# Per-head RMS norm statistics: sum of squares moved from an fp32 ones-matmul to a split float32r pair

A Trainium2 kernel in raw Bass, reviewed for correctness before it was run.

## The reference

~~~python
import jax, jax.numpy as jnp
from jax import lax
import numpy as np
D_MODEL = 2048
BATCH = 1
SEQ = 512
DEPTH = 1
PLE_DIM = 256
D_FF = 4 * D_MODEL
MIX_WIDTH = D_MODEL
HG_WIDTH = MIX_WIDTH // 2
HG_HEAD_DIM = 128
HG_HEADS = HG_WIDTH // HG_HEAD_DIM
GLA_WIDTH = MIX_WIDTH - HG_WIDTH
GLA_HEADS = 4
GLA_DV = GLA_WIDTH // GLA_HEADS
GLA_DK = GLA_DV // 2
GLA_KEY_WIDTH = GLA_HEADS * GLA_DK
GLA_GATE_RANK = 16
GLA_GATE_NORM = 16.0
CONV_WIDTH = 4
CHUNK = 64
EPS = 1e-6
SPLIT_POINTS = (
    HG_WIDTH,
    2 * HG_WIDTH,
    3 * HG_WIDTH,
    4 * HG_WIDTH,
    4 * HG_WIDTH + GLA_KEY_WIDTH,
    4 * HG_WIDTH + 2 * GLA_KEY_WIDTH,
    4 * HG_WIDTH + 2 * GLA_KEY_WIDTH + GLA_WIDTH,
    4 * HG_WIDTH + 2 * GLA_KEY_WIDTH + 2 * GLA_WIDTH,
)
IN_WIDTH = 4 * HG_WIDTH + 2 * GLA_KEY_WIDTH + 2 * GLA_WIDTH + GLA_GATE_RANK
CONV_CH = 2 * GLA_KEY_WIDTH + GLA_WIDTH
kernel_name = "hgrn2_gla_parallel_hybrid"
def rmsnorm(x, g):
    xf = x.astype(jnp.float32)
    y = xf * lax.rsqrt(jnp.mean(xf * xf, axis=-1, keepdims=True) + EPS)
    return (y * g.astype(jnp.float32)).astype(x.dtype)
def head_rmsnorm(o, g):
    B, S, H, dv = o.shape
    y = o * lax.rsqrt(jnp.mean(o * o, axis=-1, keepdims=True) + EPS)
    return (y * g.astype(jnp.float32).reshape(H, dv)).reshape(B, S, H * dv)
def causal_short_conv(x, w):
    S = x.shape[1]
    xp = jnp.pad(x, ((0, 0), (CONV_WIDTH - 1, 0), (0, 0)))
    return sum(xp[:, j:j + S] * w[j] for j in range(CONV_WIDTH))
def chunked_gated_recurrence(q, k, v, log_a):
    B, S, H, dk = q.shape
    dv = v.shape[-1]
    n = S // CHUNK
    def to_chunks(t):
        return t.astype(jnp.float32).reshape(B, n, CHUNK, H, t.shape[-1]).transpose(1, 0, 3, 2, 4)
    qc, kc, vc, ac = to_chunks(q), to_chunks(k), to_chunks(v), to_chunks(log_a)
    causal = jnp.tril(jnp.ones((CHUNK, CHUNK), dtype=bool))[:, :, None]
    def step(state, inp):
        qi, ki, vi, ai = inp
        b = jnp.cumsum(ai, axis=2)
        diff = b[:, :, :, None, :] - b[:, :, None, :, :]
        decay = jnp.exp(jnp.where(causal, diff, -jnp.inf))
        scores = jnp.einsum('bhtc,bhsc,bhtsc->bhts', qi, ki, decay)
        o_intra = jnp.einsum('bhts,bhsv->bhtv', scores, vi)
        o_inter = jnp.einsum('bhtc,bhcv->bhtv', qi * jnp.exp(b), state)
        b_last = b[:, :, -1:, :]
        k_dec = ki * jnp.exp(b_last - b)
        new_state = jnp.exp(b_last[:, :, 0, :])[..., None] * state + jnp.einsum('bhsc,bhsv->bhcv', k_dec, vi)
        return new_state, o_intra + o_inter
    state0 = jnp.zeros((B, H, dk, dv), jnp.float32)
    _, o = lax.scan(step, state0, (qc, kc, vc, ac))
    return o.transpose(1, 0, 3, 2, 4).reshape(B, S, H, dv)
def setup_inputs(seed: int = 0) -> dict:
    key = jax.random.key(seed)
    ks = jax.random.split(key, 24)
    f32 = jnp.float32
    def nrm(k, shape, scale):
        return jax.random.normal(k, shape, f32) * scale
    def gain(k, shape):
        return 1.0 + 0.02 * jax.random.normal(k, shape, f32)
    return {
        "x": nrm(ks[0], (BATCH, SEQ, D_MODEL), 1.0),
        "p": nrm(ks[1], (DEPTH, BATCH, SEQ, PLE_DIM), 1.0),
        "g_mix": gain(ks[2], (DEPTH, D_MODEL)),
        "w_in": nrm(ks[3], (DEPTH, D_MODEL, IN_WIDTH), D_MODEL ** -0.5),
        "lb_logits": nrm(ks[4], (DEPTH, HG_WIDTH), 1.0),
        "g_hg_norm": gain(ks[5], (DEPTH, HG_WIDTH)),
        "conv_w": nrm(ks[6], (DEPTH, CONV_WIDTH, CONV_CH), CONV_WIDTH ** -0.5),
        "w_gla_gate": nrm(ks[7], (DEPTH, GLA_GATE_RANK, GLA_KEY_WIDTH), GLA_GATE_RANK ** -0.5),
        "b_gla_gate": nrm(ks[8], (DEPTH, GLA_KEY_WIDTH), 0.1),
        "g_gla_norm": gain(ks[9], (DEPTH, GLA_WIDTH)),
        "w_out": nrm(ks[10], (DEPTH, MIX_WIDTH, D_MODEL), MIX_WIDTH ** -0.5),
        "g_mlp": gain(ks[11], (DEPTH, D_MODEL)),
        "w_up": nrm(ks[12], (DEPTH, D_MODEL, D_FF), D_MODEL ** -0.5),
        "w_down": nrm(ks[13], (DEPTH, D_FF, D_MODEL), D_FF ** -0.5),
        "g_ple": gain(ks[14], (DEPTH, D_MODEL)),
        "w_pg": nrm(ks[15], (DEPTH, D_MODEL, D_MODEL), D_MODEL ** -0.5),
        "w_pp": nrm(ks[16], (DEPTH, PLE_DIM, D_MODEL), PLE_DIM ** -0.5),
        "g_final": gain(ks[17], (D_MODEL,)),
    }
def reference(x, p, g_mix, w_in, lb_logits, g_hg_norm, conv_w, w_gla_gate, b_gla_gate,
              g_gla_norm, w_out, g_mlp, w_up, w_down, g_ple, w_pg, w_pp, g_final):
    f32 = jnp.float32
    B, S, _ = x.shape
    lb_cum = jnp.cumsum(jax.nn.softmax(lb_logits.astype(f32), axis=0), axis=0)
    h = x
    for l in range(DEPTH):
        u = rmsnorm(h, g_mix[l])
        z = u @ w_in[l]
        hq, hf, hi, hg, gq, gk, gv, gr, ga = jnp.split(z, SPLIT_POINTS, axis=-1)
        lb = lb_cum[l] - lb_cum[0]
        log_f = jnp.logaddexp(jnp.log(lb), jnp.log1p(-lb) + jax.nn.log_sigmoid(hf.astype(f32)))
        k_h = -jnp.expm1(log_f)
        hs = (B, S, HG_HEADS, HG_HEAD_DIM)
        o_h = chunked_gated_recurrence(hq.reshape(hs), k_h.reshape(hs), hi.reshape(hs), log_f.reshape(hs))
        y_h = head_rmsnorm(o_h, g_hg_norm[l]) * jax.nn.silu(hg.astype(f32))
        qkv = jax.nn.silu(causal_short_conv(jnp.concatenate([gq, gk, gv], axis=-1), conv_w[l]))
        cq, ck, cv = jnp.split(qkv, (GLA_KEY_WIDTH, 2 * GLA_KEY_WIDTH), axis=-1)
        log_alpha = jax.nn.log_sigmoid((ga @ w_gla_gate[l] + b_gla_gate[l]).astype(f32)) / GLA_GATE_NORM
        ks_ = (B, S, GLA_HEADS, GLA_DK)
        o_g = chunked_gated_recurrence((cq * GLA_DK ** -0.5).reshape(ks_), ck.reshape(ks_),
                                       cv.reshape(B, S, GLA_HEADS, GLA_DV), log_alpha.reshape(ks_))
        y_g = head_rmsnorm(o_g, g_gla_norm[l]) * jax.nn.silu(gr.astype(f32))
        y = jnp.concatenate([y_h, y_g], axis=-1).astype(h.dtype)
        h = h + y @ w_out[l]
        m = rmsnorm(h, g_mlp[l]) @ w_up[l]
        h = h + jnp.square(jax.nn.relu(m)) @ w_down[l]
        gate = jax.nn.sigmoid(rmsnorm(h, g_ple[l]) @ w_pg[l])
        h = h + gate * (p[l] @ w_pp[l])
    return rmsnorm(h, g_final)
_drawn_inputs = setup_inputs
def setup_inputs(seed=0):
    import zlib
    import numpy as np
    out = dict(_drawn_inputs(seed))
    spreads = {}
    factors = {'g_mix': 2.698,
     'g_hg_norm': 88.39,
     'w_gla_gate': 4.88,
     'b_gla_gate': 41.476,
     'g_gla_norm': 93.001,
     'g_mlp': 11.916,
     'g_ple': 200.0,
     'g_final': 22.337,
     'p': 8.0,
     'w_pg': 8.0,
     'w_pp': 8.0}
    for name, (base, spread) in spreads.items():
        noise = np.random.default_rng([zlib.crc32(name.encode()), seed]).standard_normal(out[name].shape)
        drawn = base * np.exp(spread * noise) if base else spread * noise
        out[name] = __import__('jax').numpy.asarray(drawn.astype(out[name].dtype))
    for name, factor in factors.items():
        out[name] = (out[name] * factor).astype(out[name].dtype)
    return out
~~~

## The kernel before

This version passed the check below.

Parts that the change does not touch are left out, as marked.

~~~python
import math
from contextlib import ExitStack
import concourse.bass as bass
from concourse import mybir
F32 = mybir.dt.float32
F32R = mybir.dt.float32r
BF16 = mybir.dt.bfloat16
U8 = mybir.dt.uint8
ALU = mybir.AluOpType
ACT = mybir.ActivationFunctionType
ds = bass.ds
P = 128
S = 512
NT = S // P
D = 2048
KT = D // P
HG_HEADS, GLA_HEADS = 8, 4
HEADS = HG_HEADS + GLA_HEADS
HG_W = HG_HEADS * P
GLA_KW = GLA_HEADS * P
GLA_W = GLA_HEADS * 2 * P
RANK = 16
IN_W = 4 * HG_W + 2 * GLA_KW + 2 * GLA_W + RANK
FF = 4 * D
PLE = 256
EPS = 1e-6
GATE_NORM = 16.0
CONV = 4
LEVELS = 7
EXP_MAX = 85.0
LN_SHIFT = 62
LN_MAX = 41.0
EARLY = 3
LAG = 8
SPLIT = 8
PARTS = 4
PART_AT = {1: (0, 0), 4: (0, 1), 6: (0, 2), 8: (1, 0), 9: (0, 3), 10: (1, 1), 12: (1, 2), 14: (1, 3)}
BEHIND = 6
FIRST_BANK = 6
AFTER = 3
ALPHA_AT = 10
LATE_AT, CROSS_AT = 4, 7
COL_Q, COL_F, COL_I, COL_G = 0, HG_W, 2 * HG_W, 3 * HG_W
COL_GQ = 4 * HG_W
COL_GK = COL_GQ + GLA_KW
COL_GV = COL_GK + GLA_KW
COL_GR = COL_GV + GLA_W
COL_CODE = IN_W - P
HG_UNITS, GLA_UNITS = 4, 6
U_HG = 0
U_CODE = U_HG + HG_UNITS * HG_HEADS
U_GLA = U_CODE + 1
U_OUT = U_GLA + GLA_UNITS * GLA_HEADS
U_MLP = U_OUT + KT
CH = 8
PAIRS = CH // 2
CHUNKS = FF // P // CH
UPS = CHUNKS * CH
U_DOWN = U_MLP + UPS
OUT_BANKS = ((1, 0, 6, 7), (2, 3, 4, 5))
OUT_QUADS = KT // 4
HALF = S // 2
GROUPS = 2 * CHUNKS
PRODUCTS = 7
HUS = 2 * PRODUCTS
GATES = GROUPS * HUS
GATE_HUS = 9
ROUNDS = ((0, (0, 1, 2, 3)), (1, (0, 1, 2, 3)), (2, (0, 1, 2, 3)), (3, (0, 1)), (3, (2, 3)))
LAST = len(ROUNDS) - 1
QUADS = (0, 8, 4, 12)
FORM_AT = (0, 1, 3, 4, 5, 2, 6)
FORM_A11, FORM_A12, FORM_SUMS = 0, 1, 3
UP_PAIRS = UPS // 2
UP_SLOTS = PRODUCTS * UP_PAIRS
TSUM_AT = (0, 1, 2, 3, 0, 1, 2, 0)
V_CONV, V_MIX, V_MLP, V_PLE, V_FINAL = 0, 64, 80, 96, 112
W_HG, W_GLA, W_LB, W_BG = 0, 8, 16, 24
N_VEC2 = 28
Y_EARLY = 2
SIG_V, SIG_A = 4, 3
POOL_STEPS = 9 + 6 * LEVELS + 4 + 1
LEVEL_AT = [(3, 0), (3, 256), (4, 0), (4, 256), (5, 0), (5, 256), (6, 0)]
# ... lines 83 to 108 left out
def build(nc, x, p, g_mix, w_in, lb_logits, g_hg_norm, conv_w, w_gla_gate, b_gla_gate, g_gla_norm,
# ... lines 110 to 118 left out
    w_pp_k = w_pp[0].rearrange("(k q) n -> q k n", q=P)
    h_dram = nc.dram_tensor("h_scratch", (4, P, 4, S), F32, kind="Internal").ap()
    forms_dram = nc.dram_tensor("forms_scratch", (CHUNKS, 2 * PRODUCTS, P, PAIRS, HALF), F32, kind="Internal").ap()
    ctx = ExitStack()
    with ctx:
        def sb(name, shape, dt=F32, stack=None):
            return (stack or ctx).enter_context(nc.sbuf_tensor(name, shape, dt))
        def sem(name):
            return ctx.enter_context(nc.semaphore(name))
        def tile(t, i):
            return t[:, ds(i, 1), :].rearrange("q o s -> q (o s)")
        region0 = -(-nc.sbuf_base // 64) * 64
        u_hi = sb("u_hi", [P, KT, S], F32R)
        u_lo = sb("u_lo", [P, KT, S], F32R)
        w_raw = sb("w_raw", [P, 2, D])
        w_hi = sb("w_hi", [P, 2, D], F32R)
        w_lo = sb("w_lo", [P, 2, D], F32R)
        ident = sb("ident", [P, P])
        ones = sb("ones", [P, P])
        vec1 = sb("vec1", [P, P])
        vec2 = sb("vec2", [P, N_VEC2])
        lb_e = sb("lb_e", [P, HG_HEADS])
        lb_r = sb("lb_r", [P, HG_HEADS])
        lb = sb("lb", [P, HG_HEADS])
        minus_one_plus_lb = sb("minus_one_plus_lb", [P, HG_HEADS])
        one_col = sb("one_col", [P, 1])
        ln_scale_col = sb("ln_scale_col", [P, 1])
        ln_shift_col = sb("ln_shift_col", [P, 1])
        x_sum = sb("x_sum", [P, NT * NT])
        x_rs = sb("x_rs", [P, 3, NT])
        rs_u = sb("rs_u", [P, S])
        reg1, reg2 = ExitStack(), ExitStack()
        region1 = nc.sbuf_base
        y = sb("y", [P, KT, S], stack=reg1)
        inverse = y[:, KT - 2, :]
        code = y[:, KT - 1, :]
        w_gate = y[:, KT - 3, :]
        x_in = y[:, :, :].rearrange("q (t c) s -> q t (c s)", t=NT)
        def mx(name, shape, dt=F32):
            return sb(name, shape, dt, reg2)
        zf = mx("zf", [P, S])
        zq = mx("zq", [P, S])
        zv = mx("zv", [P, 2, S])
        kk = mx("kk", [P, S])
        b = mx("b", [P, S])
        tmp = mx("tmp", [P, 3, S])
        kl = mx("kl", [P, 4, 256])
        kk_back = mx("kk_back", [P, NT // 2, P])
        kd_back = mx("kd_back", [P, P])
        zv_back = mx("zv_back", [P, 2, NT // 2, P])
        ql = mx("ql", [P, 4, 256])
        conv_in = mx("conv_in", [P, CONV - 1 + S])
        masks = mx("masks", [P, LEVELS, 256], U8)
        mask_diag = mx("mask_diag", [P, S], U8)
        scan_mask = mx("scan_mask", [P, S], BF16)
        zg = mx("zg", [P, 2, S])
        ez = mx("ez", [P, S])
        norm = mx("norm", [P, 3, S])
        A = mx("A", [P, NT * S])
        V = mx("V", [P, NT, 2 * P])
        decay01 = mx("decay01", [P, 1])
        w_gate_h = mx("w_gate_h", [P, P])
        x_square = zg[:, 0, :]
        x_rs_diag = norm[:, 2, :]
        rows1 = norm[:, 0, 0:P]
        rows2 = norm[:, 1, 0:P]
        mask_f = V[:, 0:2, :].rearrange("q a c -> q (a c)")
        reg2.close()
        reg1.close()
        def at(name, offset, shape, dt=F32):
            return nc.alloc_sbuf_tensor_at(name, shape, dt, offset=offset)
        h = at("h", region1 + KT * D, [P, KT, S])
        region2 = region1 + 2 * KT * D
        araw = at("araw", region2, [P, 4, S])
        ring = at("ring", region1 + 4 * D, [P, 3, D])
        sums = at("sums", region2 + 11 * D, [P, 4, HALF])
        stage = at("stage", region2 + 4 * D, [P, PRODUCTS, 2, HALF], F32R)
        tok = at("tok", region2 + 13 * D, [P, 3, NT])
        rs_neg = at("rs_neg", region2 + 13 * D + 64, [P, NT])
        rs_mlp = at("rs_mlp", region2 + 13 * D + 128, [P, 2, NT])
        forms = at("forms", region0, [P, PRODUCTS, 2, 4 * HALF], F32R)
        xs = at("xs", region0, [P, 2, 4, 2, 2, 2, HALF], F32R)
        xd = at("xd", region1, [P, 2, KT // 2, 2, HALF], F32R)
        x11 = at("x11", region1 + KT * D, [P, KT // 2, 2, HALF], F32R)
        raw2 = at("raw2", region1 + KT * D + 8 * D, [P, 2, D])
        tsum = at("tsum", region2 + 4 * D, [P, 4, 4, HALF])
        up_s3 = at("up_s3", region2 + 11 * D, [P, KT // 2, P])
        minus_a = rs_u[:, 0:HALF]
        x1 = at("x1", region1, [P, 4, S], F32R)
        x2 = at("x2", region2, [P, 12, S], F32R)
# ... lines 209 to 220 left out
        bank = [ctx.enter_context(nc.psum_tensor(f"bank{i}", [P, S], F32)) for i in range(8)]
# ... lines 222 to 239 left out
        y_lo_ready = sem("y_lo_ready")
        u_read = sem("u_read")
        xT_ps = sem("xT_ps")
        x_squared, x_stat_step, x_stat_act = sem("x_squared"), sem("x_stat_step"), sem("x_stat_act")
        diag_ready, last_squared = sem("diag_ready"), sem("last_squared")
        stat_ps = sem("stat_ps")
        decay_act, decay_step = sem("decay_act"), sem("decay_step")
        b_ready = sem("b_ready")
        sig_step, sig_act = sem("sig_step"), sem("sig_act")
        gate_zeroed, alpha_w, alpha_ps, conv_step = (
            sem("gate_zeroed"), sem("alpha_w"), sem("alpha_ps"), sem("conv_step"))
        kk_turned = sem("kk_turned")
        diff_ready, exp_ready, level_ready = sem("diff_ready"), sem("exp_ready"), sem("level_ready")
        diag_done, scores_done, cross_done, vT_done = (
            sem("diag_done"), sem("scores_done"), sem("cross_done"), sem("vT_done"))
        diag_placed, level_placed, cross_placed, v_placed = (
            sem("diag_placed"), sem("level_placed"), sem("cross_placed"), sem("v_placed"))
        decay01_ready, cross_exp, cross_ready = sem("decay01_ready"), sem("cross_exp"), sem("cross_ready")
        o_done, osq_act, osq_ready, osq_ready_hg, norm_ps = (
            sem("o_done"), sem("osq_act"), sem("osq_ready"), sem("osq_ready_hg"), sem("norm_ps"))
        norm_step, norm_act = sem("norm_step"), sem("norm_act")
        y_step, y_ready = sem("y_step"), sem("y_ready")
        a_ready, sum_step, form_hi, form_lo = sem("a_ready"), sem("sum_step"), sem("form_hi"), sem("form_lo")
        h_turned, x_raw, x_step, xs_sum = sem("h_turned"), sem("x_raw"), sem("x_step"), sem("xs_sum")
        x22_hi, x22_ready = sem("x22_hi"), sem("x22_ready")
        xd_hi, xd_ready, xs_hi, xs_ready = sem("xd_hi"), sem("xd_ready"), sem("xs_hi"), sem("xs_ready")
        h_saved = [sem(f"h_saved{i}") for i in range(3)]
        h_back = [sem(f"h_back{b}") for b in range(4)]
        up_landed = [[sem(f"up_landed{i}{u}") for u in range(2)] for i in range(2)]
        up_hi_ready, up_lo_ready, up_sum, up_done = (
            sem("up_hi_ready"), sem("up_lo_ready"), sem("up_sum"), sem("up_done"))
        up_copied, up_added, up_relu = sem("up_copied"), sem("up_added"), sem("up_relu")
        out_done, out_added, mix_squared = sem("out_done"), sem("out_added"), sem("mix_squared")
        mlp_step, mlp_act = sem("mlp_step"), sem("mlp_act")
        half_hi, half_lo, half_done, first_done, added = (
            sem("half_hi"), sem("half_lo"), sem("half_done"), sem("first_done"), sem("added"))
        w_sum, t3_ready = sem("w_sum"), sem("t3_ready")
# ... lines 277 to 598 left out
        def _(pool):
            pool.memset(ident[:], 0.0).then_inc(pool_step, 1)
            pool.wait_ge(pool_step, 1)
            pool.affine_select(out=ident[:], in_=ident[:], compare_op=ALU.not_equal, fill=1.0, base=0,
                               pattern=[[-1, P]], channel_multiplier=1).then_inc(pool_step, 1)
            pool.memset(ones[:], 1.0).then_inc(pool_step, 1)
            pool.memset(one_col[:], 1.0).then_inc(pool_step, 1)
            pool.memset(A[:], 0.0).then_inc(pool_step, 1)
# ... lines 607 to 669 left out
        def _(act):
            load_mix(act)
            act.preload_act_table_set("natural_log_exp_and_others")
            def split_hi(unit, done):
                if not isinstance(done, int) or done > 0:
                    act.wait_ge(z_done, done)
                act.wait_ge(raw_landed[unit.slot], 16 * unit.turn + 16)
                act.activation(w_hi[:, unit.slot, :], w_raw[:, unit.slot, :], ACT.Copy).then_inc(w_hi_ready, 1)
            def rms_ln_exp(buf, step, count, done, n):
                act.wait_ge(step, count)
# ... lines 680 to 688 left out
            def inverse_1_plus_exp(n, scale, src=None):
# ... lines 690 to 694 left out
                act.activation(inverse, inverse, ACT.Exp, bias=ln_shift_col[:, :], scale=-1.0).then_inc(sig_act, 1)
            def forget_gate(hd):
                n = hd.before(5, 3)
                act.wait_ge(sig_step, SIG_V * hd.sigmoid("key") + 1)
# ... lines 699 to 725 left out
            def place_cross(hd):
                act.wait_ge(cross_done, hd.H + 1)
                act.wait_ge(level_placed, LEVELS * (hd.H + 1))
                act.wait_ge(o_done, hd.H)
                act.activation(A[:, P:2 * P], bank[6][:, 2 * P:3 * P], ACT.Copy)
                act.activation(A[:, 9 * P:10 * P], bank[6][:, 3 * P:4 * P], ACT.Copy)
                act.activation(A[:, 2 * P:4 * P], bank[7][:, 0:2 * P], ACT.Copy)
                act.activation(A[:, 5 * P:7 * P], bank[7][:, 2 * P:4 * P], ACT.Copy).then_inc(cross_placed, 1)
            def place_values(hd):
                act.wait_ge(vT_done, hd.H + 1)
                for v in range(hd.vt):
                    last = act.activation(V[:, :, v * P:(v + 1) * P],
                                          bank[2 + v][:, :].rearrange("q (t c) -> q t c", c=P), ACT.Copy)
                last.then_inc(v_placed, 1)
            def output_gates(hd, between=None):
                for v in range(hd.vt):
                    silu(hd, "gate", v)
                    if v == 0 and between:
                        between()
            def square_o(hd):
                act.wait_ge(o_done, hd.H + 1)
                act.wait_ge(y_ready, hd.H)
                for v in range(hd.vt):
                    act.activation(norm[:, v, :], bank[2 + 2 * v][:, :], ACT.Square)\
                        .then_inc(osq_act if hd.gla else osq_ready_hg, 1)
            def head_norm(hd):
                rms_ln_exp((norm[:, 0, :], norm[:, 1, :]), norm_step, 5 * hd.H + 1, norm_act, 2 * hd.H)
            def iteration(hd, prev, early_y=None, next_y=None):
                def slot(j):
                    split_hi(hd.unit(j + 1), hd.unit(j).u)
                if prev:
                    slot(0)
                    place_cross(prev)
                    place_values(prev)
                    output_gates(prev, (lambda: alpha(hd)) if hd.gla else None)
                slot(1)
                if prev:
                    square_o(prev)
                else:
                    slot(2)
                if hd.gla:
                    silu(hd, "conv", 0)
                else:
                    forget_gate(hd)
                if prev:
                    slot(2)
                if prev:
                    head_norm(prev)
                if hd.gla:
                    silu(hd, "conv", 1)
                    slot(3)
                level_exps(hd, range(EARLY + 1))
                slot(hd.late - 1)
                if hd.gla:
                    silu(hd, "conv", 2)
                if early_y:
                    early_y()
                if hd.gla:
                    silu(hd, "conv", 3)
                level_exps(hd, range(EARLY + 1, LEVELS - 1))
                if hd.gla:
# ... lines 787 to 791 left out
            def part_hi(u, j):
                if u == 0 and j < PARTS - 1:
                    act.wait_ge(first_landed[j], 16)
                else:
                    act.wait_ge(raw_landed[u], 16)
                act.activation(w_hi[:, u, part_cols(j)], w_raw[:, u, part_cols(j)], ACT.Copy)\
                    .then_inc(first_hi if j < PARTS - 1 else w_hi_ready, 1)
            def square_x(n):
# ... lines 800 to 830 left out
            def split_y(tiles):
                for k in tiles:
                    act.activation(u_hi[:, k, :], y[:, k, :], ACT.Copy).then_inc(u_hi_ready, 1)
            def split_y_read(tiles):
                for k in tiles:
# ... lines 836 to 870 left out
            def x_direct_hi(i):
                r11x, r12x, r21x, r22x = blocks_of_x(i)
                act.wait_ge(x_raw, 2 * i + 1)
                if i == 0:
                    act.wait_ge(h_saved[0], 32)
                    act.wait_ge(mix_squared, 2 * NT)
                act.activation(form_up(0, i, 0), r11x, ACT.Copy).then_inc(xd_hi, 1)
                act.wait_ge(x_raw, 2 * i + 2)
                act.activation(form_up(1, i, 0), r21x, ACT.Copy).then_inc(xd_hi, 1)
            def x_last_hi(i):
                act.activation(form_up(6, i, 0), blocks_of_x(i)[3], ACT.Copy).then_inc(x22_hi, 1)
            def x_sums_hi(i):
                act.wait_ge(xs_sum, i + 1)
                act.wait_ge(z_done, U_OUT + 12 + i // 2 + 1)
                act.activation(x_sum_form(i, 0), x_sum_of(i), ACT.Copy).then_inc(xs_hi, 1)
            def up_hi(s):
                p, j = s // PRODUCTS, s % PRODUCTS
# ... lines 888 to 895 left out
                else:
                    act.wait_ge(up_sum, 4 * p + {3: 1, 4: 2, 2: 3, 6: 4}[j])
                act.activation(by_tile(hi_half(s)), source_up(p, j), ACT.Copy).then_inc(up_hi_ready, 1)
            def square_mix(q, t):
                n = NT * q + t
# ... lines 901 to 939 left out
            x_last_hi(7)
            def forms_hi(p, sums_too=True):
                a = araw[:, 2 * p % 4, :], araw[:, (2 * p + 1) % 4, :]
                act.wait_ge(a_ready, 2 * p + 2)
                if p:
                    act.wait_ge(form_stored, 16 * p)
                act.activation(stage[:, FORM_A11, 0, :], a[0][:, 0:HALF], ACT.Copy).then_inc(form_hi, 1)
                act.activation(stage[:, FORM_A12:FORM_A12 + 2, 0, :], a[1].rearrange("q (r s) -> q r s", r=2), ACT.Copy)\
                    .then_inc(form_hi, 1)
                act.wait_ge(sum_step, 3 * p + 3)
                act.activation(stage[:, FORM_SUMS:, 0, :], sums[:, :, :], ACT.Copy).then_inc(form_hi, 1)
            def copy_up(p, dst, bk, sign, kind=ACT.Copy):
                act.activation(dst, bank[bk + p % 2][:, 0:HALF], kind, scale=sign).then_inc(up_copied, 1)
            def last_copy(p):
# ... lines 954 to 993 left out
            def down_hi(G, l):
# ... lines 995 to 1011 left out
                else:
                    act.wait_ge(w22_landed, 16 * (G + 1))
                act.activation(hi_half(s), part(half_of(G, l), i), ACT.Copy).then_inc(half_hi, 1)
            for s in range(UP_SLOTS):
                p, j = s // PRODUCTS, s % PRODUCTS
# ... lines 1017 to 1063 left out
            def gate_hi(r, pos):
# ... lines 1065 to 1069 left out
                else:
                    n = quad_of(r, pos)
                    act.wait_ge(pg_landed[n % 3], 16 * (n // 3 + 1))
                    src = part(ring[:, n % 3, :], place_in(r, pos) % 2)
                act.activation(hi_half(s), src, ACT.Copy).then_inc(half_hi, 1)
            def gate_exp(q, t):
                act.wait_ge(gate_step, gate_clamped(q, t))
# ... lines 1077 to 1102 left out
            def place_pp(q, t):
                act.wait_ge(half_done, gate_hu(round_of(q, t), 4) + 1)
                if q:
                    act.wait_ge(gate_step, gate_added(q - 1, t))
                act.activation(pp[:, t, :], bank[4 * (q % 2) + t][:, :], ACT.Copy).then_inc(pp_placed, 1)
            def gates_of(r, at):
                q, tiles = ROUNDS[r]
# ... lines 1110 to 1132 left out
            for r, (q, tiles) in enumerate(ROUNDS):
                for pos in range(GATE_HUS):
# ... lines 1135 to 1140 left out
                    if r == 0:
# ... lines 1142 to 1146 left out
                        if pos == 5:
                            for f in range(2):
                                act.wait_ge(xg_turned, KT + f + 1)
                                act.activation(p_hi[:, f, :], bank[2 + f][:, :], ACT.Copy).then_inc(xg_hi, 1)
                            for n in range(2 * NT, 4 * NT):
                                square_h(n)
# ... lines 1153 to 1181 left out
        def _(v):
# ... lines 1183 to 1219 left out
            def apply_silu(hd, what, j, z, scale=1.0, also=None):
                refine_inverse(hd.sigmoid(what, j))
                if also is not None:
                    v.scalar_tensor_tensor(out=back(also), in0=tiles_of(z, 1), scalar=-scale, in1=tiles_of(inverse, 1),
                                           op0=ALU.mult, op1=ALU.mult).then_inc(kk_turned, 1)
# ... lines 1225 to 1234 left out
            def evacuate_values(unit, bk):
# ... lines 1236 to 1238 left out
                v.tensor_tensor(tiles_of(zv[:, 0, :], 0), tiles_of(ps, 0), tiles_of(rs_u[:, :], 0), ALU.mult)\
                    .then_inc(z_evac, 1)
            def forget_gate(hd, between=None):
                v.wait_ge(z_evac, hd.unit(0).u + 1)
                v.wait_ge(cross_done, hd.H)
# ... lines 1244 to 1273 left out
            def conv(hd, i, dst, ct):
                n = (4 * hd.h + i) * 4
                tap = lambda j: vec1[:, ds(ct + V_CONV + 16 * j, 1)]
                v.wait_ge(z_evac, hd.unit((0, 1, 2, 3)[i]).u + 1)
                v.tensor_scalar(dst, conv_in[:, CONV - 1:CONV - 1 + S], tap(CONV - 1), None, ALU.mult)\
# ... lines 1279 to 1282 left out
                                           op0=ALU.mult, op1=ALU.add).then_inc(conv_step, 1)
                v.wait_ge(conv_step, n + CONV)
                clamp(hd, "conv", i, dst)
            def difference(hd, lv):
                L = LEVELS * hd.H
                if lv == 0:
                    v.wait_ge(b_ready, hd.H + 1)
                    v.wait_ge(level_ready, L)
                    v.wait_ge(cross_done, hd.H)
                if lv >= 2:
                    v.wait_ge(level_ready, L + lv - 1)
                bv = b[:, :].rearrange("q (n c) -> q n c", c=2 << lv)
                ref = bv[:, :, (1 << lv) - 1:1 << lv].to_broadcast([P, S // (2 << lv), 2 << lv])
                v.tensor_tensor(tmp[:, lv % 2, :].rearrange("q (n c) -> q n c", c=2 << lv), bv, ref,
                                ALU.subtract).then_inc(diff_ready, 1)
            def square_sum(hd):
                v.wait_ge(osq_act, 2 * hd.h + 2)
                v.tensor_tensor(norm[:, 0, :], norm[:, 0, :], norm[:, 1, :], ALU.add).then_inc(osq_ready, 1)
            def level_products(hd, levels):
                for lv in levels:
                    L = LEVELS * hd.H + lv
                    d = tmp[:, lv % 2, :]
                    v.wait_ge(exp_ready, L + 1)
                    if lv >= 4:
                        v.wait_ge(scores_done, L - 3)
                    for odd in range(2):
                        v.tensor_tensor(packed(kl[:, lv % 4, :], lv, odd), left_of_tiles(kk[:, :], lv, odd),
                                        left_of_tiles(d, lv, odd), ALU.mult)
                    v.tensor_tensor(halves(ql[:, lv % 4, :], lv), right(zq[:, :], lv), right(d, lv), ALU.mult)\
                        .then_inc(level_ready, 1)
                    if lv + 2 < LEVELS:
                        difference(hd, lv + 2)
            def cross_decay(hd):
                v.wait_ge(b_ready, hd.H + 1)
                v.wait_ge(level_ready, LEVELS * (hd.H + 1))
                v.tensor_tensor(decay01[:], b[:, P - 1:P], b[:, 2 * P - 1:2 * P], ALU.add)\
                    .then_inc(decay01_ready, 1)
# ... lines 1320 to 1330 left out
            def counted(value):
                if not isinstance(value, int):
                    v.compute_val(value)
                return value
# ... lines 1335 to 1369 left out
            def head_mean(hd):
                v.wait_ge(norm_ps, hd.H + 1)
                mean_square(norm_bufs, bank[3][:, :], hd.vt * P, norm_step)
            def head_output(hd):
                refine(norm_bufs, norm[:, 1, :], norm_step, 5 * hd.H + 1, norm_act, 2 * hd.H + 2)
                v.wait_ge(norm_step, 5 * hd.H + 5)
                v.wait_ge(sig_step, SIG_V * (hd.sigmoid("gate", hd.vt - 1) + 1))
                for j in range(hd.vt):
# ... lines 1378 to 1380 left out
                    gain = vec2[:, ds(hd.h * 2 + (W_GLA + j), 1)] if hd.gla else vec2[:, ds(hd.h + W_HG, 1)]
                    v.scalar_tensor_tensor(out=norm[:, 2, :], in0=bank[2 + 2 * j][:, :], scalar=gain,
                                           in1=norm[:, 1, :], op0=ALU.mult, op1=ALU.mult).then_inc(y_step, 1)
                    v.wait_ge(y_step, n + 1)
                    done = y_ready if j == hd.vt - 1 else y_step
                    v.tensor_tensor(tile(y, hd.h * 2 + (HG_HEADS + j) if hd.gla else hd.h), norm[:, 2, :],
                                    zg[:, j, :], ALU.mult).then_inc(done, 1)
            def iteration(hd, prev, early_y=None, next_y=None):
                def slot(j):
                    split_lo(hd.unit(j + 1))
                if prev:
                    slot(0)
                    place_levels(prev, range(EARLY, LEVELS))
                    if not hd.gla:
                        output_gate(prev)
                    elif prev.gla:
                        output_gate(prev, {0: lambda: alpha_in(hd), 1: lambda: alpha_out(hd)})
                    else:
                        output_gate(prev, {0: lambda: alpha_in(hd)}, {0: lambda: alpha_out(hd)})
                if prev is None:
                    slot(1)
                    v.wait_ge(stat_ps, 1)
                    v.tensor_copy(rs_u[:], bank[2][:, :]).then_inc(x_stat_step, 1)
                    v.wait_ge(x_stat_step, 8)
                evacuate(hd.unit(0), conv_in[:, CONV - 1:] if hd.gla else zf[:])
                if prev:
                    slot(1)
                if hd.gla:
                    conv(hd, 0, kk[:], hd.h + 4)
                    if prev.gla:
                        square_sum(prev)
                    apply_silu(hd, "conv", 0, kk[:], also=kk_back[:, :, :])
                    evacuate(hd.unit(1), conv_in[:, CONV - 1:])
                elif prev:
                    forget_gate(hd)
                    difference(hd, 0)
                    difference(hd, 1)
                    evacuate(hd.unit(1), zq[:])
                else:
                    def query():
                        evacuate(hd.unit(1), zq[:])
                        slot(2)
                    forget_gate(hd, query)
                    difference(hd, 0)
                    difference(hd, 1)
                if prev:
                    slot(2)
                    head_mean(prev)
                if hd.gla:
                    conv(hd, 1, zq[:], hd.h)
                if prev:
                    head_output(prev)
                if hd.gla:
# ... lines 1434 to 1436 left out
                v.wait_ge(sig_step, SIG_V * (hd.operands() + 1))
                if not hd.gla:
                    v.wait_ge(z_evac, hd.unit(1).u + 1)
                if prev is None:
# ... lines 1441 to 1469 left out
                cross_products(hd)
                if not hd.gla:
                    evacuate(hd.unit(3), zg[:, 0, :])
            def part_lo(u, j):
# ... lines 1474 to 1726 left out
            def add_products(u):
                j = u % PRODUCTS
                A = 2 if u // PRODUCTS % 2 == 0 else 0
# ... lines 1730 to 1939 left out
        def _(pe):
            def tri(ps, whi, wlo, xhi, xlo, start, stop, shared=False):
                pe.matmul(ps, whi, xhi, start=start, stop=False, skip_group_check=shared)
                pe.matmul(ps, whi, xlo, start=False, stop=False, skip_group_check=shared)
                return pe.matmul(ps, wlo, xhi, start=False, stop=stop, skip_group_check=shared)
            def wtiles(unit, k, m=0, cols=P):
                at = k * cols + m * P
                return w_hi[:, unit.slot, at:at + P], w_lo[:, unit.slot, at:at + P]
            def product(unit, r, bk, between=(), rows=range(KT), read=None):
                pe.wait_ge(w_lo_ready, unit.u + 1)
                if not isinstance(r, int) or r >= 2:
                    pe.wait_ge(z_evac, r - 1)
                for k in rows:
                    if k in between:
                        between[k]()
                    last = tri(bank[bk][:, :], *wtiles(unit, k), u_hi[:, k, :], u_lo[:, k, :], k == 0, k == KT - 1)
                    if read is not None and k < KT - 1:
                        last.then_inc(read, 1)
                if rows[-1] == KT - 1:
                    last.then_inc(z_done, 1)
            def early_scores(hd):
                pe.wait_ge(sig_step, SIG_V * (hd.operands() + 1))
                if not hd.gla:
                    pe.wait_ge(z_evac, hd.unit(1).u + 1)
                pe.wait_ge(y_ready, hd.H)
                for t in range(NT):
                    last = pe.matmul(bank[2][:, t * P:(t + 1) * P], kk_back[:, t // 2, :] if t % 2 else row(kk, t), row(zq, t), start=True, stop=True)
                last.then_inc(diag_done, 1)
                for lv in range(EARLY - 1):
                    level_scores(hd, lv)
            def level_scores(hd, lv):
                pe.wait_ge(level_ready, LEVELS * hd.H + lv + 1)
                bk, at = LEVEL_AT[lv]
                for t in range(NT // 2):
                    last = pe.matmul(bank[bk][:, at + t * P:at + (t + 1) * P], row(kl[:, lv % 4, :], t),
                                     row(ql[:, lv % 4, :], t), start=True, stop=True)
                last.then_inc(scores_done, 1)
            def late_scores(hd, levels=range(EARLY, LEVELS - 1)):
# ... lines 1978 to 1980 left out
            def cross_scores(hd):
                pe.wait_ge(cross_ready, hd.H + 1)
                pe.wait_ge(cross_placed, hd.H)
                kd, qd = tmp[:, 2, :], tmp[:, 0, :]
                pe.matmul(bank[6][:, 2 * P:3 * P], row(kd, 0), row(qd, 0), start=True, stop=True)
                pe.matmul(bank[6][:, 3 * P:4 * P], row(kd, 2), row(qd, 3), start=True, stop=True)
                pe.matmul(bank[7][:, 0:2 * P], row(kd, 3), qd[:, P:3 * P], start=True, stop=True)
                pe.matmul(bank[7][:, 2 * P:4 * P], kd_back[:, :], qd[:, P:3 * P], start=True, stop=True)\
                    .then_inc(cross_done, 1)
            def values(hd):
# ... lines 1991 to 1996 left out
                        last = pe.transpose(bank[2 + v][:, t * P:(t + 1) * P], zv_back[:, v, t // 2, :] if t % 2 else row(zv[:, v, :], t),
                                            ident[:, :])
                last.then_inc(vT_done, 1)
            def outputs(hd):
                pe.wait_ge(level_placed, LEVELS * (hd.H + 1))
                pe.wait_ge(cross_placed, hd.H + 1)
                pe.wait_ge(v_placed, hd.H + 1)
                for v in range(hd.vt):
                    for t in range(NT):
                        last = pe.matmul(bank[2 + 2 * v][:, t * P:S], V[:, t, v * P:(v + 1) * P],
                                         A[:, t * S:3 * P * t + S], start=(t == 0), stop=(t == NT - 1))
                last.then_inc(o_done, 1)
            def square_sums(hd):
                if isinstance(hd.h, int) and hd.H == HEADS - 1:
                    pe.wait_ge(osq_act, 2 * GLA_HEADS)
                    pe.matmul(bank[3][:, :], ones[:, :], norm[:, 0, :], start=True, stop=False)
                    pe.matmul(bank[3][:, :], ones[:, :], norm[:, 1, :], start=False, stop=True).then_inc(norm_ps, 1)
                    return
                if hd.gla:
                    pe.wait_ge(osq_ready, hd.h + 1)
                else:
                    pe.wait_ge(osq_ready_hg, hd.h + 1)
                pe.matmul(bank[3][:, :], ones[:, :], norm[:, 0, :], start=True, stop=True).then_inc(norm_ps, 1)
            def alpha(hd):
                pe.wait_ge(alpha_w, hd.h + 1)
                pe.wait_ge(z_evac, U_CODE + 1)
                pe.wait_ge(level_placed, LEVELS * hd.H)
                pe.matmul(bank[5][:, :], w_gate_h[:, :], code, start=True, stop=True).then_inc(alpha_ps, 1)
            def first_iteration(hd):
                def step(j, k):
                    last = tri(bank[j][:, :], *wtiles(hd.unit(j), k), u_hi[:, k, :], u_lo[:, k, :], k == 0, k == KT - 1)
                    if k == KT - 1:
                        last.then_inc(z_done, 1)
                def parts(u, k):
                    if k % (KT // PARTS) == 0:
                        j = k * PARTS // KT
                        if j < PARTS - 1:
                            pe.wait_ge(first_lo, (PARTS - 1) * u + j + 1)
                        else:
                            pe.wait_ge(w_lo_ready, u + 1)
                for k in range(KT):
# ... lines 2038 to 2054 left out
                pe.wait_ge(diag_ready, NT)
                pe.matmul(bank[2][:, :], ones[:, :], x_rs_diag, start=True, stop=True).then_inc(stat_ps, 1)
                product(hd.unit(2), 0, FIRST_BANK)
                product(hd.unit(3), hd.unit(3).u, hd.unit(3).slot, rows=range(SPLIT))
                early_scores(hd)
                product(hd.unit(3), hd.unit(3).u, hd.unit(3).slot, {SPLIT + AFTER: lambda: level_scores(hd, EARLY - 1)},
                        rows=range(SPLIT, KT))
            def iteration(hd, prev):
                between = {LATE_AT: lambda: late_scores(prev, range(EARLY, LEVELS)),
                           CROSS_AT: lambda: (cross_scores(prev), values(prev))}
                if hd.gla:
                    between[ALPHA_AT] = lambda: alpha(hd)
                product(hd.unit(0), hd.unit(0).u, hd.unit(0).slot, between)
                outputs(prev)
                product(hd.unit(1), hd.unit(1).u, hd.unit(1).slot)
                square_sums(prev)
                for j in range(2, hd.units):
                    third = {AFTER: lambda: level_scores(hd, EARLY - 1)} if j == hd.late - 1 else ()
                    product(hd.unit(j), hd.unit(j).u, hd.unit(j).slot, third,
                            read=u_read if j == GLA_UNITS - 1 else None)
# ... lines 2075 to 2243 left out
            def down_half(G, l):
                s, j, i = HUS * G + l, l // 2, l % 2
                f = FORM_AT[j]
                A = 2 if G % 2 == 0 else 0
# ... lines 2248 to 2342 left out
_INS = ["x", "p", "g_mix", "w_in", "lb_logits", "g_hg_norm", "conv_w", "w_gla_gate", "b_gla_gate", "g_gla_norm",
        "w_out", "g_mlp", "w_up", "w_down", "g_ple", "w_pg", "w_pp", "g_final"]
def kernel(**inputs):
# ... lines 2346 to 2350 left out
    for name in _INS:
        a = np.ascontiguousarray(inputs[name])
        arrays[f"in_{name}"] = a
        args.append(nc.dram_tensor(f"in_{name}", a.shape, mybir.dt.from_np(a.dtype), kind="ExternalInput").ap())
    args.append(nc.dram_tensor("out_0", (1, S, D), F32, kind="ExternalOutput").ap())
# ... lines 2356 to 2359 left out
~~~

## The change

The per-head mean square is a ones-matrix matmul over the squared outputs. This version replaces the fp32 matmul with two float32r matmuls that accumulate into the same bank. ScalarE rounds the squares to float32r as the high part, and VectorE subtracts to get the low part. Both parts live in the two rows of `norm` that are idle at that moment, through a float32r alias, and `ones` gets a float32r alias as well. The last head keeps its own fp32 path.

~~~diff
--- before.py
+++ after.py
@@ -133,8 +133,9 @@
         w_raw = sb("w_raw", [P, 2, D])
         w_hi = sb("w_hi", [P, 2, D], F32R)
         w_lo = sb("w_lo", [P, 2, D], F32R)
         ident = sb("ident", [P, P])
+        ones_at = nc.sbuf_base
         ones = sb("ones", [P, P])
         vec1 = sb("vec1", [P, P])
         vec2 = sb("vec2", [P, N_VEC2])
         lb_e = sb("lb_e", [P, HG_HEADS])
@@ -172,8 +173,9 @@
         mask_diag = mx("mask_diag", [P, S], U8)
         scan_mask = mx("scan_mask", [P, S], BF16)
         zg = mx("zg", [P, 2, S])
         ez = mx("ez", [P, S])
+        norm_at = nc.sbuf_base
         norm = mx("norm", [P, 3, S])
         A = mx("A", [P, NT * S])
         V = mx("V", [P, NT, 2 * P])
         decay01 = mx("decay01", [P, 1])
@@ -186,8 +188,11 @@
         reg2.close()
         reg1.close()
         def at(name, offset, shape, dt=F32):
             return nc.alloc_sbuf_tensor_at(name, shape, dt, offset=offset)
+        norm_parts = at("norm_parts", norm_at, [P, 3, S], F32R)
+        square_hi, square_lo = norm_parts[:, 1, :], norm_parts[:, 2, :]
+        ones_r = at("ones_r", ones_at, [P, P], F32R)
         h = at("h", region1 + KT * D, [P, KT, S])
         region2 = region1 + 2 * KT * D
         araw = at("araw", region2, [P, 4, S])
         ring = at("ring", region1 + 4 * D, [P, 3, D])
@@ -254,8 +259,9 @@
             sem("diag_done"), sem("scores_done"), sem("cross_done"), sem("vT_done"))
         diag_placed, level_placed, cross_placed, v_placed = (
             sem("diag_placed"), sem("level_placed"), sem("cross_placed"), sem("v_placed"))
         decay01_ready, cross_exp, cross_ready = sem("decay01_ready"), sem("cross_exp"), sem("cross_ready")
+        osq_hi, osq_lo = sem("osq_hi"), sem("osq_lo")
         o_done, osq_act, osq_ready, osq_ready_hg, norm_ps = (
             sem("o_done"), sem("osq_act"), sem("osq_ready"), sem("osq_ready_hg"), sem("norm_ps"))
         norm_step, norm_act = sem("norm_step"), sem("norm_act")
         y_step, y_ready = sem("y_step"), sem("y_ready")
@@ -747,8 +753,14 @@
                 act.wait_ge(y_ready, hd.H)
                 for v in range(hd.vt):
                     act.activation(norm[:, v, :], bank[2 + 2 * v][:, :], ACT.Square)\
                         .then_inc(osq_act if hd.gla else osq_ready_hg, 1)
+            def square_parts(hd):
+                if hd.gla:
+                    act.wait_ge(osq_ready, hd.h + 1)
+                else:
+                    act.wait_ge(osq_ready_hg, hd.h + 1)
+                act.activation(square_hi, norm[:, 0, :], ACT.Copy).then_inc(osq_hi, 1)
             def head_norm(hd):
                 rms_ln_exp((norm[:, 0, :], norm[:, 1, :]), norm_step, 5 * hd.H + 1, norm_act, 2 * hd.H)
             def iteration(hd, prev, early_y=None, next_y=None):
                 def slot(j):
@@ -760,12 +772,16 @@
                     output_gates(prev, (lambda: alpha(hd)) if hd.gla else None)
                 slot(1)
                 if prev:
                     square_o(prev)
+                    if not prev.gla:
+                        square_parts(prev)
                 else:
                     slot(2)
                 if hd.gla:
                     silu(hd, "conv", 0)
+                    if prev.gla:
+                        square_parts(prev)
                 else:
                     forget_gate(hd)
                 if prev:
                     slot(2)
@@ -1297,8 +1313,11 @@
                                 ALU.subtract).then_inc(diff_ready, 1)
             def square_sum(hd):
                 v.wait_ge(osq_act, 2 * hd.h + 2)
                 v.tensor_tensor(norm[:, 0, :], norm[:, 0, :], norm[:, 1, :], ALU.add).then_inc(osq_ready, 1)
+            def square_rest(hd):
+                v.wait_ge(osq_hi, hd.H + 1)
+                v.tensor_tensor(square_lo, norm[:, 0, :], square_hi.bitcast(F32), ALU.subtract).then_inc(osq_lo, 1)
             def level_products(hd, levels):
                 for lv in levels:
                     L = LEVELS * hd.H + lv
                     d = tmp[:, lv % 2, :]
@@ -1408,12 +1427,16 @@
                 if hd.gla:
                     conv(hd, 0, kk[:], hd.h + 4)
                     if prev.gla:
                         square_sum(prev)
+                    else:
+                        square_rest(prev)
                     apply_silu(hd, "conv", 0, kk[:], also=kk_back[:, :, :])
+                    if prev.gla:
+                        square_rest(prev)
                     evacuate(hd.unit(1), conv_in[:, CONV - 1:])
                 elif prev:
-                    forget_gate(hd)
+                    forget_gate(hd, lambda: square_rest(prev))
                     difference(hd, 0)
                     difference(hd, 1)
                     evacuate(hd.unit(1), zq[:])
                 else:
@@ -2011,13 +2034,11 @@
                     pe.wait_ge(osq_act, 2 * GLA_HEADS)
                     pe.matmul(bank[3][:, :], ones[:, :], norm[:, 0, :], start=True, stop=False)
                     pe.matmul(bank[3][:, :], ones[:, :], norm[:, 1, :], start=False, stop=True).then_inc(norm_ps, 1)
                     return
-                if hd.gla:
-                    pe.wait_ge(osq_ready, hd.h + 1)
-                else:
-                    pe.wait_ge(osq_ready_hg, hd.h + 1)
-                pe.matmul(bank[3][:, :], ones[:, :], norm[:, 0, :], start=True, stop=True).then_inc(norm_ps, 1)
+                pe.wait_ge(osq_lo, hd.H + 1)
+                pe.matmul(bank[3][:, :], ones_r[:, :], square_hi, start=True, stop=False)
+                pe.matmul(bank[3][:, :], ones_r[:, :], square_lo, start=False, stop=True).then_inc(norm_ps, 1)
             def alpha(hd):
                 pe.wait_ge(alpha_w, hd.h + 1)
                 pe.wait_ge(z_evac, U_CODE + 1)
                 pe.wait_ge(level_placed, LEVELS * hd.H)
~~~

## The check

The check is the build for the chip, then a run in the instruction-level simulator with its race detector on. The run must end, and the outputs must be finite and agree with the reference within bounds. The ways it can end:

A. it passes
B. a data race: two accesses to the same memory (SBUF, PSUM or DRAM) that nothing orders, a PSUM bank conflict among them
C. a semaphore race: a wait that different increments can meet, or an increment or clear that is not ordered with a wait and can change what the wait sees
D. deadlock or hang: instructions wait on each other for ever, whether the build finds the cycle, the simulator stops, or the run times out
E. NaN or inf turns up in an output or on the way
F. wrong values: finite, but they differ from the reference by more than the check allows
G. a read of memory that was never written or still holds another tile's data, or an access out of bounds
H. the build refuses the kernel: no space, an operand or instruction that the hardware rules do not allow, or a check of the builder such as low-precision accumulation
I. the chip stops the program with an error

## The review, before the run

**Row 1 of `norm` (`square_hi`).** ScalarE writes it.
- For an HG head, its last earlier users are the previous head's `head_output` and the start-up `rows2`. `square_o` has already passed `act.wait_ge(y_ready, hd.H)` and `o_done >= H+1`. At H = 0 the `y_ready` wait is trivial, but `o_done >= 1` comes from PE after its start-up transposes.
- For a GLA head, row 1 still holds the second square. Its only reader is `square_sum`, whose completion raises `osq_ready`, and `square_parts` waits for `hd.h + 1`. Safe.

**Row 2 (`square_lo`).** VectorE writes it after `v.wait_ge(osq_hi, hd.H + 1)`.
- The previous user is the `y` product that raised `y_ready`, which ScalarE waited for before raising `osq_hi`.
- At H = 0 the earlier user is `x_rs_diag`. PE read it before `stat_ps`, and VectorE waited for that. Safe.

**Row 0.**
- For HG, ScalarE's Square raises `osq_ready_hg`. The Copy waits on that and raises `osq_hi`, so VectorE is ordered after both.
- For GLA, VectorE wrote row 0 itself. The chain `osq_ready` → ScalarE → `osq_hi` closes the same-engine read-after-write.
- `head_mean` overwrites row 0 only after `norm_ps`, hence after every reader.

**PE reads.** PE waits on `osq_lo`, which covers `osq_hi` transitively. `norm_ps` sits on the second matmul, so both reads are over before `head_mean`, the ScalarE ln/exp and the row-2 write in `head_output`. Bank 3 is used in the same place as before, with `start=True` on the first matmul and `stop=True` on the second.

**Counts.** `osq_hi` and `osq_lo` rise once per head, for H = 0..10.
- HG heads 0..7 use the HG branch, including head 7 as `prev` of the first GLA head.
- GLA heads 0..2 use the GLA branch.
- Every wait is H + 1, and each semaphore has a single incrementing engine.
- Head 11 takes the early return in `square_sums` and needs neither semaphore.

**Deadlock.**
- HG after HG: ScalarE runs `square_parts` before `forget_gate`. VectorE waits for it inside its own `forget_gate`. It needs `o_done`, which PE issues after unit 0 with level, cross and value placement already behind it, and `y_ready`, which VectorE raised in the iteration before.
- GLA after HG: ScalarE raises `osq_hi` before `silu`; VectorE waits between `conv` and `apply_silu`.
- GLA after GLA: VectorE does `conv`, `square_sum`, `apply_silu`, `square_rest`; ScalarE does `square_o`, `silu`, `square_parts`. `silu` needs only the clamp at the end of `conv`, and `square_parts` needs only `square_sum`.
- PE stops before unit 2. VectorE reaches `square_rest` without needing unit 2. No cycle. The exact spot of `between` in `forget_gate` is not shown, but any spot works.

**Alias addresses.** `ones_at` is read right after `ident` (512 bytes). `norm_at` is read right after `ez`. The odd size is `conv_in` at 2060 bytes. Everything from `masks` on (1792, 512, 1024, 4096, 2048) is a multiple of 64, so any padding has been applied before `norm_at`. Both aliases start where the originals do.

**Numerics.** 1.0 is exact in float32r. High plus low keeps nearly the whole fp32 mantissa, and the products with one accumulate in fp32 in PSUM. This is the same split the weights already use. The output norm sees only rounding-level change.

**Dtypes.** Both matmul operands are float32r. `norm_parts` rows are written as float32r. The subtraction reads `square_hi.bitcast(F32)`, so its inputs are plain fp32.

**Least trust.** `ones_r` is a float32r operand whose own tensor is never written; its bytes come from `pool.memset(ones[:], 1.0)` in fp32. A build rule that demands a rounding producer, or any named writer, could refuse it. At byte level the memory is written long before, and PE has already read `ones` in the statistics matmul. The kernel already lays many tensors over the same addresses.

Chances: A 82, B 4, C 1, D 3, E 1, F 2, G 1, H 6, I 0.

Forecast: A

## The result

The version read memory that it had not written, or went out of bounds.

~~~text
RuntimeError: Attempt to read data for sbuf tensor ones_r_50 (id: 49) accessed memory that's potentially conflicting with
  - ones (line 125, 
~~~

## The repair

A later version passed the same check. Against the failing version:

~~~diff
--- before.py
+++ after.py
@@ -128,20 +128,20 @@
         def tile(t, i):
             return t[:, ds(i, 1), :].rearrange("q o s -> q (o s)")
         region0 = -(-nc.sbuf_base // 64) * 64
         u_hi = sb("u_hi", [P, KT, S], F32R)
         u_lo = sb("u_lo", [P, KT, S], F32R)
         w_raw = sb("w_raw", [P, 2, D])
         w_hi = sb("w_hi", [P, 2, D], F32R)
         w_lo = sb("w_lo", [P, 2, D], F32R)
         ident = sb("ident", [P, P])
-        ones_at = nc.sbuf_base
-        ones = sb("ones", [P, P])
+        ones_r = sb("ones", [P, P], F32R)
+        ones = ones_r[:, :].bitcast(F32)
         vec1 = sb("vec1", [P, P])
         vec2 = sb("vec2", [P, N_VEC2])
         lb_e = sb("lb_e", [P, HG_HEADS])
         lb_r = sb("lb_r", [P, HG_HEADS])
         lb = sb("lb", [P, HG_HEADS])
         minus_one_plus_lb = sb("minus_one_plus_lb", [P, HG_HEADS])
         one_col = sb("one_col", [P, 1])
         ln_scale_col = sb("ln_scale_col", [P, 1])
         ln_shift_col = sb("ln_shift_col", [P, 1])
@@ -185,19 +185,18 @@
         rows1 = norm[:, 0, 0:P]
         rows2 = norm[:, 1, 0:P]
         mask_f = V[:, 0:2, :].rearrange("q a c -> q (a c)")
         reg2.close()
         reg1.close()
         def at(name, offset, shape, dt=F32):
             return nc.alloc_sbuf_tensor_at(name, shape, dt, offset=offset)
         norm_parts = at("norm_parts", norm_at, [P, 3, S], F32R)
         square_hi, square_lo = norm_parts[:, 1, :], norm_parts[:, 2, :]
-        ones_r = at("ones_r", ones_at, [P, P], F32R)
         h = at("h", region1 + KT * D, [P, KT, S])
         region2 = region1 + 2 * KT * D
         araw = at("araw", region2, [P, 4, S])
         ring = at("ring", region1 + 4 * D, [P, 3, D])
         sums = at("sums", region2 + 11 * D, [P, 4, HALF])
         stage = at("stage", region2 + 4 * D, [P, PRODUCTS, 2, HALF], F32R)
         tok = at("tok", region2 + 13 * D, [P, 3, NT])
         rs_neg = at("rs_neg", region2 + 13 * D + 64, [P, NT])
         rs_mlp = at("rs_mlp", region2 + 13 * D + 128, [P, 2, NT])
~~~

## Why

**The fault.** The change makes a second tensor over the bytes of `ones`:

`ones_at = nc.sbuf_base`
`ones = sb("ones", [P, P])`
`ones_r = at("ones_r", ones_at, [P, P], F32R)`

`at` calls `nc.alloc_sbuf_tensor_at`, so `ones_r` is a tensor of its own and not a view of `ones`. In the code shown, nothing ever writes through that name. The ones are stored by `pool.memset(ones[:], 1.0).then_inc(pool_step, 1)`, which marks those bytes as data of `ones`.

**Order of events.**
1. GpSimd's memset fills `ones`.
2. `first_iteration` reads it under the same name in `pe.matmul(bank[2][:, :], ones[:, :], x_rs_diag, start=True, stop=True)`. That read is accepted.
3. In the next `iteration`, `square_sums(prev)` runs for head 0. It waits for `osq_lo` to reach 1 and issues `pe.matmul(bank[3][:, :], ones_r[:, :], square_hi, start=True, stop=False)`. In program order this is the first read of `ones_r`.
4. The tool looks up the bytes, finds that they belong to `ones`, and refuses: "Attempt to read data for sbuf tensor ones_r_50 (id: 49) accessed memory that's potentially conflicting with", followed by `ones`.

The message does not print the instruction. Step 3 rests on the fact that only the two new matmuls in `square_sums` read `ones_r`.

**Why the other alias is not refused.** `norm_parts` is made the same way over `norm`. Each of its rows that is read is first written under its own name: `square_hi` by ScalarE's Copy and `square_lo` by VectorE's subtract. Row 0 is only used through `norm`. The repair keeps `norm_parts` unchanged and passes, so overlapping tensors are not refused as such. As far as these two runs show, what is refused is a read under a name that did not write the bytes.

**The repair.** Two lines put one tensor under both names:

`ones_r = sb("ones", [P, P], F32R)`
`ones = ones_r[:, :].bitcast(F32)`

The memset now writes, and the matmuls read, the same tensor, with `ones` as an fp32 view. Removing `ones_at` and the `at("ones_r", ...)` line completes this. Nothing else differs between the two versions in the diff. The new semaphores, the split of the squares, the two accumulating float32r matmuls and `norm_at` are all untouched and pass the check. An fp32 memset read as float32r is accepted too, so the dtype was not the objection.

**Cure or silence.** By the code, the refused read would have found 1.0. `ones_at` is taken directly before `ones` is allocated, and every tensor ahead of it from `u_hi` on has a per-partition size that is a multiple of 64 bytes, so no padding should fall between. On that count the repair changes whose data the bytes are, not the bytes themselves. It also removes the hand-computed address, which is a real gain: the view cannot drift from its storage.

**Not settled.** The tool text breaks off after the first conflicting tensor, so it does not show whether a neighbour was listed as well, which would point to a shifted address. No run prints the address of `ones_r` or of `ones`.

## On a chip

Probably only the checker objects: if `ones_at` equals the address of `ones`, as the tensor sizes in the code indicate, the matmul reads the 1.0 values that the memset stored, and PE has already used them in the `x_rs_diag` matmul. This rests on the code alone; nothing was run on a chip.

## The review in hindsight

The review found the right place and chose the wrong outcome. It wrote that `ones_r` is "a float32r operand whose own tensor is never written" and that a rule demanding "any named writer" could refuse it. It tied that to a build rule, gave G 1 and forecast A.

The step that closed the suspicion was: "At byte level the memory is written long before", with "The kernel already lays many tensors over the same addresses." It assumed that the check looks at bytes only, and that the older overlays set a precedent for this one. They do not. The overlays whose writers can be followed above are written through their own name: `forms_hi` writes the high halves of `stage`, and in this change ScalarE and VectorE fill `square_hi` and `square_lo` before they are read. `ones_r` inherits its contents from another tensor, and no example of that is visible in the passing version.

Listing writer and reader by tensor name would have separated the two new aliases: `norm_parts` has writers, `ones_r` has none. The same change also contains the form the repair uses, `square_hi.bitcast(F32)`, a view that stays within one tensor.

No fault showed in the semaphore counts, deadlock order and row reuse that the review traced; the repair leaves all of that unchanged and passes.

## What to carry to other kernels

When a change lays a second tensor over an existing address, list the writers and readers for each name separately. A name that is read but never written is refused here even though the other name wrote the bytes, while `norm_parts`, an overlay written under its own name before being read, passed. To read at another dtype data that a memset stored, allocate one tensor and take a `bitcast` view of it, as the repair does with `ones`. Check also that the stored values suit the other dtype, since the view converts nothing; 1.0 is exact in float32r.
